# A change to a kernel

A Trainium2 kernel in raw Bass. Each change is traced through the code before it is run; then its result is given, and at the end why.

## The inputs

From the reference program:

~~~python
D_MODEL = 1024
BATCH = 1
SEQ = 512
DEPTH = 2
CHUNK = 64
D_MIX = D_MODEL
HEAD_DIM = 64
N_Q_HEADS = 8
N_KV_HEADS = 2
GQA_GROUP = N_Q_HEADS // N_KV_HEADS
D_ATTN = N_Q_HEADS * HEAD_DIM
D_KV = N_KV_HEADS * HEAD_DIM
WINDOW = 128
WINDOW_CHUNKS = WINDOW // CHUNK
ROPE_THETA = 10000.0
D_LRU = D_MIX - D_ATTN
LRU_BLOCKS = 8
LRU_BLOCK_DIM = D_LRU // LRU_BLOCKS
LRU_CONV_WIDTH = 4
LRU_C = 8.0
D_IN_PROJ = D_ATTN + 2 * D_KV + 2 * D_LRU
D_FF = 3 * D_MODEL
FFN_CONV_WIDTH = 3
N_MOD = 6
NORM_EPS = 1e-6
MASK_VALUE = -1e30
kernel_name = "hybrid_swa_sink_rglru_convffn_sandwich_adaln"
~~~

The reference program's inputs, by name, type and shape:

~~~text
x: float32 [1, 512, 1024]
c: float32 [1, 1024]
positions: int32 [1, 512]
ada_w: float32 [2, 1024, 6144]
ada_b: float32 [2, 6144]
mix_pre_g: float32 [2, 1024]
mix_post_g: float32 [2, 1024]
w_in: float32 [2, 1024, 1792]
attn_sinks: float32 [2, 8]
lru_conv_w: float32 [2, 4, 512]
lru_conv_b: float32 [2, 512]
lru_w_a: float32 [2, 8, 64, 64]
lru_b_a: float32 [2, 512]
lru_w_x: float32 [2, 8, 64, 64]
lru_b_x: float32 [2, 512]
lru_lambda: float32 [2, 512]
grp_g_attn: float32 [2, 512]
grp_g_lru: float32 [2, 512]
w_out: float32 [2, 1024, 1024]
ffn_pre_g: float32 [2, 1024]
ffn_post_g: float32 [2, 1024]
ffn_w_up: float32 [2, 1024, 6144]
ffn_conv_w: float32 [2, 3, 6144]
ffn_conv_b: float32 [2, 6144]
ffn_w_down: float32 [2, 3072, 1024]
~~~

## The kernel

This version passes the check below. Parts that the changes do not touch are left out, as marked.

~~~python
import numpy as np
import concourse.bass as bass
from concourse import mybir
from contextlib import ExitStack
P = 128
DEPTH, SEQ, D = 2, 512, 1024
CHUNK, HD, NQ, NKV = 64, 64, 8, 2
D_ATTN, D_LRU = 512, 512
DFF = 3072
EPS = 1e-6
MASK = -1e30
THETA = 10000.0
KT = D // P
AT, LT = D_ATTN // P, D_LRU // P
QT = SEQ // P
PAIRS = DFF // P
GROUPS = PAIRS // KT
PROJ = ["k"] + ["q"] * AT + ["v"] + ["x"] * LT + ["g"] * LT
NPROJ = len(PROJ)
NOUT = KT
GSTEP = 3 * KT
NCH = NPROJ + NOUT + GROUPS * GSTEP
NMOD = 6
CONVW = 4
# ... lines 25 to 52 left out
        self.sem, self.n, self.marks = sem, 0, 0
# ... lines 54 to 57 left out
GRP = 6
SLOTS_W = 6
PE_SHIFT = (1, 3, 5, 7)
SLAB = GRP * P
HALF = SEQ // 2
BACK = 2
def build(nc, A):
# ... lines 65 to 67 left out
    with ctx:
# ... lines 69 to 78 left out
        def sem(name):
            return ctx.enter_context(nc.semaphore(name))
# ... lines 81 to 84 left out
        I = sb("I", [P, 4, SEQ])
# ... lines 86 to 103 left out
        ones = sb("ones", [P, P])
        ident = sb("ident", [P, P])
        R = sb("R", [P, 4, SEQ])
# ... lines 107 to 122 left out
        ps = ctx.enter_context(nc.psum_tensor("ps", [P, 8 * SEQ], fp32))
        def bank(b, n=1):
            return ps[:, b * SEQ:(b + n) * SEQ]
        def xt(j):
            return x[:, j * SEQ:(j + 1) * SEQ]
        def yt(j):
            return y[:, j * SEQ:(j + 1) * SEQ]
# ... lines 130 to 150 left out
        RING = [n for n in range(DEPTH * NCH) if n not in SIDE]
        def ring_next(n, ahead):
            at_ = RING.index(n) + ahead
# ... lines 154 to 174 left out
        def block_pair(n, kt):
            if n < GRP:
                at_ = slice(kt * SLAB + n * P, kt * SLAB + (n + 1) * P)
# ... lines 178 to 205 left out
        last_sq = sqo[0:2]
# ... lines 207 to 211 left out
        chunk_done, half_done = sem("chunk_done"), sem("half_done")
# ... lines 213 to 225 left out
        ssq_ready, cols_ready, sd_ready = sem("ssq_ready"), sem("cols_ready"), sem("sd_ready")
        rs_ready, rb_ready = sem("rs_ready"), sem("rb_ready")
        post_summed, post_cols, post_sd = sem("post_summed"), sem("post_cols"), sem("post_sd")
        post_rs, post_rb = sem("post_rs"), sem("post_rb")
        fac_ready, last_ready, y_scaled = sem("fac_ready"), sem("last_ready"), sem("y_scaled")
        x_half, xsq_ready, x_summed = sem("x_half"), sem("xsq_ready"), sem("x_summed")
        x_cols, x_sd, x_rs, x_rb = sem("x_cols"), sem("x_sd"), sem("x_rs"), sem("x_rb")
        sq_ready, sq_used = sem("sq_ready"), sem("sq_used")
# ... lines 234 to 239 stand in the diff
        swap_ready, v_pad = sem("swap_ready"), sem("v_pad")
        gate_mm, gates_done, aT_ready, b2_ready = sem("gate_mm"), sem("gates_done"), sem("aT_ready"), sem("b2_ready")
        root_ready, gated_ready, drive_ready = sem("root_ready"), sem("gated_ready"), sem("drive_ready")
# ... lines 243 to 245 left out
        gelu_ready, l_ready, lsq_ready = sem("gelu_ready"), sem("l_ready"), sem("lsq_ready")
        out_copied = sem("out_copied")
        p_base, p_taps, p_gelu, p_mul = sem("p_base"), sem("p_taps"), sem("p_gelu"), sem("p_mul")
        pair_hi, dn_half = sem("pair_hi"), sem("dn_half")
# ... lines 250 to 257 left out
        def pair_done(l, stage, h, i):
            if h == 0:
                return half_done, halves_before(l, stage) + i + 1
            first = [0, NPROJ, FFN0, NCH - GRP][stage]
# ... lines 262 to 267 stand in the diff
        POST_BANK = [1, 7]
        X_BANK = [6, 7]
        def norm_half(l, k, h):
            return 2 * (2 * l + k) + h + 1
        def folded(l, k, h):
            return h == 0 or (k == 1 and l == DEPTH - 1)
# ... lines 274 to 283 left out
        def two_heads(two, w):
            first = two * 2 * SEQ + w * P
            return y[:, first:first + P]
        def turned(j, n, h):
            first = j // 2 * 2 * SEQ + h * SEQ + j % 2 * CHUNK
            step = 2 * SEQ - CHUNK if j % 2 else CHUNK
            if n == 1:
                rows = y[:, first:first + SEQ].rearrange("p (w m q) -> p w m q", w=4, m=2)
# ... lines 292 to 307 left out
        FIRST_X = PROJ.index("x")
# ... lines 309 to 341 left out
        def _(sp):
# ... lines 343 to 358 left out
            def refill(n):
# ... lines 360 to 364 left out
                else:
                    sp.wait_ge(chunk_done, ring_next(n, -SLOTS_W) + 1)
# ... lines 367 to 387 left out
            for l in range(DEPTH):
                for i in range(NCH):
# ... lines 390 to 393 left out
                    if i in (NPROJ - 1, NCH - KT - 1):
                        first = l * NCH + (NPROJ + NOUT if i == NPROJ - 1 else NCH) - 2
                        sp.wait_ge(chunk_done, l * NCH + i + 1)
# ... lines 397 to 400 left out
            for q in range(2):
                sp.wait_ge(x_half, halves + q + 1)
                sp.dma_start(out4[:, 4 * q:4 * q + 4, part_of(0)], x4[:, 4 * q:4 * q + 4, part_of(0)]).then_inc(stored, 16)
            for q in range(4):
                sp.wait_ge(x_half, halves + 2 + q + 1)
                sp.dma_start(out4[:, 2 * q:2 * q + 2, part_of(1)], x4[:, 2 * q:2 * q + 2, part_of(1)]).then_inc(stored, 16)
            sp.wait_ge(stored, 16 * 6)
        @block.gpsimd
        def _(pool):
# ... lines 410 to 425 left out
            def link(ins):
                W.mark(ins)
                pool.wait_ge(pool_self, W.n)
# ... lines 429 to 454 left out
            pool.wait_ge(o_mm, QT)
# ... lines 456 to 465 left out
        def _(act):
# ... lines 467 to 476 left out
            def sd_step(m, src, dim, groups=1):
                act.wait_ge(cols_ready, m + 1)
                nc.scalar.activation(sd8[:, 0:groups * QT], src[:, 0:groups * QT], ACT.Sqrt, bias=eps,
                                     scale=1.0 / dim).then_inc(sd_ready, 1)
            def square(l, k, s, src):
                if s >= 2 or l or k:
                    act.wait_ge(sq_used, add_no(l, k, s) - 2)
                nc.scalar.activation(sqb[add_no(l, k, s) % 2], src, ACT.Square).then_inc(sq_ready, 1)
            def post_root(l, k, h):
                at_ = slice(2 * h, 2 * h + 2)
                act.wait_ge(post_cols, norm_half(l, k, h))
                sums = bank(STAT_BANK[h])[:, 0:2]
                if k == 0:
                    nc.scalar.activation(sdp[:, at_], sums, ACT.Sqrt, scale=1.0 / D).then_inc(post_sd, 1)
# ... lines 491 to 496 left out
            def x_root(l, k, h):
                act.wait_ge(x_cols, norm_half(l, k, h))
                nc.scalar.activation(sdx[:, 2 * h:2 * h + 2], bank(STAT_BANK[h])[:, 2:4], ACT.Sqrt, bias=eps,
                                     scale=1.0 / D).then_inc(x_sd, 1)
            def hi_half(l, k, h, j):
                bias = mod[:, l * NMOD + 3, :] if k == 0 else mod[:, (l + 1) * NMOD, :]
                act.wait_ge(tmp_ready, h_ready(l, k, h, j))
                if j >= 4 and h == 0:
                    act.wait_ge(chunk_done, l * NCH + (NPROJ + NOUT if k == 0 else NCH))
                nc.scalar.activation(hH[:, j, part_of(h)], yt(j)[:, part_of(h)], ACT.Identity,
                                     bias=bias[:, j:j + 1], scale=1.0).then_inc(hi_ready, 1)
# ... lines 508 to 524 left out
            def rope_tables():
# ... lines 526 to 531 left out
                nc.scalar.activation(cosT[:, :], cosT[:, :], ACT.Identity, bias=ones[:, 0:1],
                                     scale=-2.0).then_inc(rope_ready, 1)
            for kt in range(KT):
# ... lines 535 to 540 left out
                nc.scalar.activation(hH[:, kt, :], rt(kt), ACT.Identity, bias=mod[:, 0, kt:kt + 1],
                                     scale=1.0).then_inc(hi_ready, 1)
            split_step(GRP)
            def in_swaps(l, h, i):
                if i < 2:
                    cols = slice(0, 2 * HALF)
                else:
                    cols = slice(0, HALF)
                act.wait_ge(*pair_done(l, IN_, h, i))
                if rope_no(l, h, i) > 2:
                    act.wait_ge(rope_done, rope_no(l, h, i) - 2)
                if i == 2:
                    if h == 0:
                        act.wait_ge(v_pad, l + 1)
                    nc.scalar.activation(vT[:, CHUNK + h * HALF:CHUNK + (h + 1) * HALF],
                                         pair_bank(h, i)[:, HALF:2 * HALF], ACT.Copy).then_inc(v_copied, 1)
                for q4 in range(4):
                    o = q4 ^ 1
                    last = nc.scalar.activation(swaps[rope_no(l, h, i) % 2][32 * q4:32 * q4 + 32, cols],
                                                pair_bank(h, i)[32 * o:32 * o + 32, cols], ACT.Copy)
                last.then_inc(swap_ready, 1)
            for l in range(DEPTH):
                B = l * NCH
                par_l = par[:, l, :]
                def x_bias(j):
                    act.wait_ge(chunk_done, B + FIRST_X + j + 1)
                    nc.scalar.activation(xc[:, j, :], bank(in_bank(FIRST_X + j)), ACT.Identity, bias=pcol(l, "lcb", j),
                                         scale=pcol(l, "lcw", (CONVW - 1) * LT + j)).then_inc(x_base, 1)
# ... lines 569 to 596 left out
                def decays(j):
# ... lines 598 to 601 left out
                    nc.scalar.activation(R[:, j, :], R[:, j, :], ACT.Tanh, bias=half_log,
                                         scale=half_log).then_inc(aT_ready, 1)
# ... lines 604 to 857 left out
                for g in range(GROUPS):
                    for c in range(GRP if g == 0 else 0, 2 * KT):
# ... lines 860 to 867 left out
                        act.wait_ge(chunk_done, n + 1)
                        col = g * KT + p + (c % 2) * PAIRS
                        nc.scalar.activation(
                            R[:, c % 4, :], bank(up_bank(u)), ACT.Identity,
                            bias=par_l[:, COLS["fcb"] + col:COLS["fcb"] + col + 1],
                            scale=pcol(l, "fcw", 2 * 2 * PAIRS + col)).then_inc(f_base, 1)
                        if c % 2:
                            act.wait_ge(f_mul, f_no(l, u) // 2)
                            nc.scalar.activation(mH[:, p, :], I[:, 2 + p % 2, :], ACT.Copy).then_inc(act_hi, 1)
# ... lines 877 to 882 left out
                D0 = B + down_no(GROUPS - 1, 0)
                N0 = B + NCH
                def scale(j, part):
                    if l == DEPTH - 1:
                        nc.scalar.activation(scaled[j // 4][:, j % 4, part], yt(j)[:, part], ACT.Copy,
                                             scale=fac[:, l, 3, j:j + 1]).then_inc(y_scaled, 1)
# ... lines 889 to 893 left out
                split_step(D0 + 6)
                split_step(D0 + 7)
                if l == DEPTH - 1:
                    act.wait_ge(fac_ready, 2 * l + 2)
                scale(0, slice(0, SEQ))
                scale(1, slice(0, SEQ))
                def down_squares(h, i):
                    act.wait_ge(dn_half, l * 6 + 3 * h + i + 1)
                    src = y4[:, 2 + 2 * i:4 + 2 * i, part_of(h)]
                    two = lambda t: t.rearrange("p (j t) -> p j t", j=2)
                    if i == 0:
                        nc.scalar.activation(two(sum_of[h]), src, ACT.Square)
                    elif i == 1:
                        s = 1 + h
                        act.wait_ge(sq_used, add_no(l, 1, s) - 2)
                        nc.scalar.activation(two(sqb[add_no(l, 1, s) % 2]), src, ACT.Square).then_inc(sq_ready, 1)
                    else:
                        nc.scalar.activation(two(last_sq[h]), src, ACT.Square).then_inc(last_ready, 1)
                    scale(2 + 2 * i, part_of(h))
                    scale(3 + 2 * i, part_of(h))
                split_step(N0)
                down_squares(0, 0)
                split_step(N0 + 1)
                down_squares(0, 1)
# ... lines 918 to 925 stand in the diff
                split_step(N0 + 2)
                x_squares(l, 1, 0, 0)
                split_step(N0 + 3)
# ... lines 929 to 931 left out
                hi_half(l, 1, 0, 0)
                hi_half(l, 1, 0, 1)
                down_squares(1, 2)
                hi_half(l, 1, 0, 2)
                hi_half(l, 1, 0, 3)
                hi_half(l, 1, 0, 4)
                post_root(l, 1, 1)
                hi_half(l, 1, 0, 5)
                split_step(N0 + 4)
                hi_half(l, 1, 0, 6)
                hi_half(l, 1, 0, 7)
# ... lines 943 to 957 stand in the diff
            V = Tally(dve_self)
            TT, TS, STT = nc.vector.tensor_tensor, nc.vector.tensor_scalar, nc.vector.scalar_tensor_tensor
            def self_wait():
                dve.wait_ge(dve_self, V.n)
            def link(ins):
                V.mark(ins)
                self_wait()
            def lo_chunk(n):
                if n is None or n >= DEPTH * NCH:
                    return
                dve.wait_ge(w_hi, w_no(n))
                TT(low_of(n), raw_of(n), high_of(n).bitcast(fp32), ALU.subtract).then_inc(w_lo, 1)
# ... lines 970 to 990 left out
            def factors(l, which):
# ... lines 992 to 996 left out
                elif which == 1:
                    TT(fac[:, l, which, :], m, g, ALU.mult).then_inc(fac_ready, 1)
# ... lines 999 to 1001 left out
            def add_square(l, k, s, h):
                dve.wait_ge(sq_ready, add_no(l, k, s))
                TT(sum_of[h], sum_of[h], sqb[add_no(l, k, s) % 2], ALU.add).then_inc(sq_used, 1)
                dve.wait_ge(sq_used, add_no(l, k, s))
            def all_added(l, k, h):
                if folded(l, k, h):
                    first = sum_of[h][:, 0:HALF]
# ... lines 1009 to 1012 left out
            def post_recip(l, k, h):
                dve.wait_ge(post_sd, norm_half(l, k, h))
                at_ = slice(2 * h, 2 * h + 2)
                nc.vector.reciprocal(rsp[:, at_], sdp[:, at_]).then_inc(post_rs, 1)
            def x_update(l, k, h, q):
                dve.wait_ge(post_rb, norm_half(l, k, h))
                if k == 0:
                    dve.wait_ge(out_copied, l * KT + 4 * h + 4)
                xs, ys = x4[:, 4 * q:4 * q + 4, part_of(h)], y4[:, 4 * q:4 * q + 4, part_of(h)]
                rb = bank(POST_BANK[h])[:, 0:HALF]
                final = k == 1 and l == DEPTH - 1
                if final:
                    ys = scaled[q][:, :, part_of(h)]
# ... lines 1026 to 1033 left out
                if final and h:
                    for j in range(2):
                        two = slice(2 * j, 2 * j + 2)
                        TT(xs[:, two, :], xs[:, two, :], ys[:, two, :], ALU.add).then_inc(x_half, 1)
                else:
                    TT(xs, xs, ys, ALU.add).then_inc(x_half, 1)
            def x_fold(l, k, h, q):
                dve.wait_ge(xsq_ready, 2 * (norm_half(l, k, h) - 1) + q + 1)
                TT(xsq[q][:, 0:2 * HALF], xsq[q][:, 0:2 * HALF], xsq[q][:, 2 * HALF:], ALU.add).then_inc(x_summed, 1)
            def x_recip(l, k, h):
                dve.wait_ge(x_sd, norm_half(l, k, h))
                at_ = slice(2 * h, 2 * h + 2)
                nc.vector.reciprocal(rsx[:, at_], sdx[:, at_]).then_inc(x_rs, 1)
            def tmp_half(l, k, h, j):
                gains = fac[:, l, 2, :] if k == 0 else fac[:, l + 1, 0, :]
                dve.wait_ge(x_rb, norm_half(l, k, h))
                dve.wait_ge(x_half, 2 * (norm_half(l, k, h) - 1) + j // 4 + 1)
                STT(out=yt(j)[:, part_of(h)], in0=xt(j)[:, part_of(h)], scalar=gains[:, j:j + 1],
                    in1=bank(X_BANK[h])[:, 0:HALF], op0=ALU.mult, op1=ALU.mult).then_inc(tmp_ready, 1)
            def lo_half(l, k, h, j):
                bias = mod[:, l * NMOD + 3, :] if k == 0 else mod[:, (l + 1) * NMOD, :]
                dve.wait_ge(hi_ready, h_ready(l, k, h, j))
                STT(out=hL[:, j, part_of(h)], in0=yt(j)[:, part_of(h)], scalar=bias[:, j:j + 1],
                    in1=hi_of(hL)[:, j, part_of(h)], op0=ALU.add, op1=ALU.subtract).then_inc(lo_ready, 1)
# ... lines 1058 to 1063 left out
            TT(csil, craw, ctmp, ALU.mult).then_inc(csil_ready, 1)
# ... lines 1065 to 1073 left out
            for h in range(1, 4):
                dve.wait_ge(presq_ready, h + 1)
                TT(scr[:, :], scr[:, :], presq[h], ALU.add).then_inc(presq_used, 1)
                dve.wait_ge(presq_used, h)
            TT(ssq, scr[:, 0:SEQ], scr[:, SEQ:2 * SEQ], ALU.add).then_inc(ssq_ready, 1)
# ... lines 1079 to 1082 left out
            for kt in range(KT):
# ... lines 1084 to 1088 left out
                if kt == 0:
                    dve.wait_ge(sd_ready, 1)
                    nc.vector.reciprocal(rs8[:, 0:QT], sd8[:, 0:QT]).then_inc(rs_ready, 1)
# ... lines 1092 to 1107 left out
                TT(mod[:, 0, kt:kt + 1], sums, bias_col(0, kt, 1), ALU.add).then_inc(shift_ready, 1)
                dve.wait_ge(slab_hi, kt + 1)
                TT(slab_of(wL, kt), slab_of(raw, kt), slab_of(wH, kt).bitcast(fp32), ALU.subtract).then_inc(slab_lo, 1)
# ... lines 1111 to 1119 left out
            def rope(l, h, i):
                wide = 2 if i < 2 else 1
                cols = slice(0, wide * HALF)
                r = rope_no(l, h, i)
                t1 = [scr[:, SEQ:SEQ + wide * HALF], R[:, 3, 0:wide * HALF]][r % 2]
                t2 = swaps[r % 2][:, cols]
                turn = lambda table: table[:, part_of(h)].unsqueeze(1).broadcast_to([P, wide, HALF])
                both = lambda t: t.rearrange("p (j t) -> p j t", j=wide)
                dve.wait_ge(swap_ready, r)
                V.mark(TT(both(t1), both(pair_bank(h, i)[:, cols]), turn(cosT), ALU.mult))
                link(TT(both(t2), both(t2), turn(sinT), ALU.mult))
                if i == 0:
                    TT(kd[:, CHUNK + h * HALF:CHUNK + (h + 1) * HALF], t1[:, 0:HALF], t2[:, 0:HALF], ALU.add)
                    windows = lambda t: t[:, HALF:].rearrange("p (w q) -> p w q", w=4)
                    TT(turned(0, 1, h), windows(t1), windows(t2), ALU.add).then_inc(rope_done, 1)
                elif i == 1:
                    windows = lambda t: t.rearrange("p (j w q) -> p j w q", j=2, w=4)
                    TT(turned(1, 2, h), windows(t1), windows(t2), ALU.add).then_inc(rope_done, 1)
                else:
                    windows = lambda t: t.rearrange("p (w q) -> p w q", w=4)
                    TT(turned(3, 1, h), windows(t1), windows(t2), ALU.add).then_inc(rope_done, 1)
            for l in range(DEPTH):
                B = l * NCH
# ... lines 1143 to 1151 left out
                def softmax(t):
                    m8, e8 = mx[t % 2], es[t % 2]
                    sink = par_l[:, COLS["sink"]:COLS["sink"] + NQ]
                    dve.wait_ge(s_mm, l * QT + t + 1)
# ... lines 1156 to 1162 left out
                    TT(e8, sink, m8, ALU.add).then_inc(s_sub, 1)
                def normalise(t):
                    sc = scores[t % 2].rearrange("p (s k) -> p s k", s=NQ)
                    e8, d8 = es[t % 2], den[t % 2]
                    dve.wait_ge(s_exp, l * QT + t + 1)
                    link(TT(d8, d8, e8, ALU.add))
                    link(nc.vector.reciprocal(d8, d8))
                    TT(sc, sc, d8.unsqueeze(2).broadcast_to([P, NQ, P]), ALU.mult).then_inc(p_ready, 1)
                def taps(j):
                    acc = bank(in_bank(FIRST_X + j))
                    dve.wait_ge(x_base, l * LT + j + 1)
                    for k in range(CONVW - 2, -1, -1):
                        back = CONVW - 1 - k
                        ins = STT(out=xc[:, j, back:], in0=acc[:, 0:SEQ - back],
# ... lines 1177 to 1180 left out
                    ins.then_inc(taps_done, 1)
# ... lines 1182 to 1188 left out
                def gated(j):
                    dve.wait_ge(gates_done, l * LT + j + 1)
                    STT(out=I[:, j, :], in0=I[:, j, :], scalar=1.0, in1=xc[:, j, :],
                        op0=ALU.add, op1=ALU.mult).then_inc(gated_ready, 1)
                def drive(j):
                    dve.wait_ge(root_ready, l + 1)
                    dve.wait_ge(gated_ready, l * LT + j + 1)
                    TT(I[:, j, :], I[:, j, :], R[:, j, :], ALU.mult).then_inc(drive_ready, 1)
                def scan(j):
                    dve.wait_ge(drive_ready, l * LT + j + 1)
                    nc.vector.tensor_tensor_scan(yt(AT + j), Adec[:, j, :], I[:, j, :], 0.0,
                                                 ALU.mult, ALU.add).then_inc(scan_done, 1)
                def product(j):
# ... lines 1202 to 1206 left out
                    TT(yt(AT + j), yt(AT + j), xc[:, j, :], ALU.mult).then_inc(l_ready, 1)
                def attn_low(t):
                    dve.wait_ge(attn_hi, l * QT + t + 1)
                    at_ = slice(t * P, (t + 1) * P)
                    for j in range(AT):
# ... lines 1212 to 1217 stand in the diff
                    TT(ratio, sd8[:, 0:QT], rs8[:, QT:2 * QT], ALU.mult).then_inc(rs_ready, 1)
                    V.mark(STT(out=eps_a, in0=sd8[:, 0:QT], scalar=EPS * D, in1=sd8[:, 0:QT], op0=ALU.mult, op1=ALU.mult))
                def lru_scaled(j):
                    dve.wait_ge(rb_ready, l + 2)
                    STT(out=yt(AT + j), in0=yt(AT + j), scalar=pcol(l, "g_lru", j), in1=bank(7),
                        op0=ALU.mult, op1=ALU.mult).then_inc(lru_tmp, 1)
                def lru_low(j):
                    dve.wait_ge(lru_hi, lru_no(l, j))
                    TT(mL[:, AT + j, :], yt(AT + j), mH[:, AT + j, :].bitcast(fp32), ALU.subtract).then_inc(lru_lo, 1)
                O0 = B + NPROJ
                if l == 0:
# ... lines 1229 to 1236 left out
                    rope(l, 0, 0)
                    rope(l, 0, 1)
                    mod_unit(19)
                    rope(l, 0, 2)
# ... lines 1241 to 1291 left out
                    drive(3)
                    scan(2)
                    product(1)
                    product(2)
# ... lines 1296 to 1302 stand in the diff
                    lru_scaled(1)
                    lru_scaled(2)
                    lru_scaled(3)
                    lru_low(0)
# ... lines 1307 to 1310 left out
                else:
                    rope(l, 1, 0)
# ... lines 1313 to 1316 left out
                    rope(l, 1, 1)
                    rope(l, 1, 2)
# ... lines 1319 to 1357 left out
                    scan(2)
                    lo_chunk(O0 + 4)
                    product(2)
# ... lines 1361 to 1367 stand in the diff
                    lru_scaled(2)
                    lru_low(0)
                    lru_low(1)
# ... lines 1371 to 1376 left out
                def pair_taps(h, p):
                    dve.wait_ge(p_base, l * 6 + 3 * h + p + 1)
                    at_ = h * HALF
                    for back in (1, BACK):
                        for c in (2 * p, 2 * p + 1):
                            col = p + (c % 2) * PAIRS
                            w = pcol(l, "fcw", (2 - back) * 2 * PAIRS + col)
                            buf, acc = R[:, c % 4, :], pair_bank(h, p)[:, (c % 2) * HALF:(c % 2 + 1) * HALF]
                            if h:
                                V.mark(STT(out=buf[:, at_:at_ + back], in0=edge[:, c, BACK - back:BACK], scalar=w,
                                           in1=buf[:, at_:at_ + back], op0=ALU.mult, op1=ALU.add))
                            ins = STT(out=buf[:, at_ + back:at_ + HALF], in0=acc[:, 0:HALF - back], scalar=w,
                                      in1=buf[:, at_ + back:at_ + HALF], op0=ALU.mult, op1=ALU.add)
# ... lines 1390 to 1396 left out
                    ins.then_inc(p_taps, 1)
# ... lines 1398 to 1402 left out
                def pair_low(h, p):
# ... lines 1404 to 1407 left out
                    ins = TT(mL[:, p, part_of(h)], I[:, 2 + p % 2, part_of(h)], mH[:, p, part_of(h)].bitcast(fp32),
                             ALU.subtract)
                    if h:
                        ins.then_inc(act_lo, 1)
# ... lines 1412 to 1490 left out
                for g in range(GROUPS):
                    for c in range(GRP if g == 0 else 0, 2 * KT):
# ... lines 1493 to 1497 left out
                        buf, acc = R[:, c % 4, :], bank(up_bank(u))
# ... lines 1499 to 1504 left out
                        if c % 2:
                            dve.wait_ge(f_gelu, f_no(l, u) // 2)
                            dve.wait_ge(f_taps, f_no(l, u))
                            TT(I[:, 2 + p % 2, :], I[:, p % 2, :], buf, ALU.mult).then_inc(f_mul, 1)
# ... lines 1509 to 1515 left out
                    for j in range(KT):
                        n = B + down_no(g, j)
                        dve.wait_ge(chunk_done, n + 1)
                        acc = bank(4 + j % 2)
                        if g == 0:
                            nc.vector.tensor_copy(yt(j), acc).then_inc(dn_read, 1)
                        else:
                            TT(yt(j), acc, yt(j), ALU.add).then_inc(dn_read, 1)
                        lo_chunk(ring_next(n, SLOTS_W - 1))
                        units(down_no(g, j))
                D0 = B + down_no(GROUPS - 1, 0)
                N0 = B + NCH
                last_l = l == DEPTH - 1
                def down_full(j):
                    dve.wait_ge(chunk_done, D0 + j + 1)
                    TT(yt(j), bank(4 + j % 2), yt(j), ALU.add).then_inc(dn_read, 1)
                def down_half(h, i):
                    dve.wait_ge(*pair_done(l, DOWN_, h, i))
                    ys = y4[:, 2 + 2 * i:4 + 2 * i, part_of(h)]
                    TT(ys, pair_bank(h, i).rearrange("p (j t) -> p j t", j=2), ys, ALU.add).then_inc(dn_half, 1)
                down_full(0)
                lo_chunk(D0 + 5)
                down_full(1)
                lo_chunk(D0 + 6)
                lo_chunk(D0 + 7)
                factors(l, 3)
                dve.wait_ge(sq_ready, add_no(l, 1, 0))
                TT(sum_full, sum_full, sqb[add_no(l, 1, 0) % 2], ALU.add).then_inc(sq_used, 1)
                dve.wait_ge(sq_used, add_no(l, 1, 0))
                lo_chunk(N0)
                down_half(0, 0)
                lo_chunk(N0 + 1)
                down_half(0, 1)
                add_square(l, 1, 1, 0)
                all_added(l, 1, 0)
                down_half(0, 2)
                if last_l:
                    post_recip(l, 1, 0)
                    down_half(1, 0)
                    x_update(l, 1, 0, 0)
                    down_half(1, 1)
# ... lines 1557 to 1563 stand in the diff
                    continue
                factors(l + 1, 0)
                post_recip(l, 1, 0)
                down_half(1, 0)
# ... lines 1568 to 1570 left out
                down_half(1, 1)
# ... lines 1572 to 1580 left out
                down_half(1, 2)
# ... lines 1582 to 1607 left out
                lo_half(l, 1, 1, 1)
                tmp_half(l, 1, 1, 3)
                lo_half(l, 1, 1, 2)
# ... lines 1611 to 1624 stand in the diff
            def mm(out, a, b, start, stop, **kw):
                return nc.tensor.matmul(out, a, b, start=start, stop=stop, **kw)
            def tile_products(acc, n, hi_, lo_, ready=None, midway=None):
                pe.wait_ge(w_lo, w_no(n))
                for kt in range(KT):
# ... lines 1630 to 1632 left out
                    if ready:
                        hi_sem, hi_value, lo_sem, lo_value = ready(kt)
                        pe.wait_ge(hi_sem, hi_value)
                        mm(acc, a, hi_[:, kt, :], kt == 0, False)
                        mm(acc, al, hi_[:, kt, :], False, False)
                        pe.wait_ge(lo_sem, lo_value)
                        last = mm(acc, a, lo_[:, kt, :], False, kt == KT - 1)
                        continue
                    mm(acc, a, hi_[:, kt, :], kt == 0, False)
                    mm(acc, a, lo_[:, kt, :], False, False)
                    last = mm(acc, al, hi_[:, kt, :], False, kt == KT - 1)
                last.then_inc(chunk_done, 1)
            def pair_mm(out, a, b, start, stop):
                return nc.tensor.matmul(out, a, b, start=start, stop=stop, skip_group_check=True)
            def half_products(acc, n, h, hi_, lo_, kts, opens, closes, ready=None):
                for kt in kts:
                    a, al = block_pair(n, kt)
                    first = opens and kt == kts[0]
# ... lines 1651 to 1665 left out
            def finish(last, h, c):
                if h:
                    last.then_inc(chunk_done, 1)
# ... lines 1669 to 1726 left out
            def norm_cols():
# ... lines 1728 to 1730 left out
                last.then_inc(cols_ready, 1)
            def part_mm(out, a, b, start, stop):
                return nc.tensor.matmul(out, a, b, start=start, stop=stop, skip_group_check=True)
            def half_sums(h, at_, src, opens, closes, parts=2):
                for t in range(2):
                    for g in range(parts):
                        first = g * HALF + t * P
# ... lines 1738 to 1745 left out
            def post_early(l, k, h):
                pe.wait_ge(post_summed, norm_half(l, k, h))
# ... lines 1748 to 1750 left out
                if k == 1 and not folded(l, k, h):
                    for t in range(2):
                        first = h * HALF + t * P
                        part_mm(bank(STAT_BANK[h])[:, t:t + 1], sum_full[:, first:first + P], ones[:, 0:1],
                                False, False)
            def post_final(l, k, h):
                pe.wait_ge(last_ready, norm_half(l, k, h))
                half_sums(h, 0, last_sq[h], False, True).then_inc(post_cols, 1)
            def post_spread(l, k, h):
                pe.wait_ge(post_rs, norm_half(l, k, h))
                half_spread(POST_BANK[h], h, rsp).then_inc(post_rb, 1)
            def x_early(l, k, h):
                pe.wait_ge(x_summed, 2 * norm_half(l, k, h) - 1)
                half_sums(h, 2, xsq[0], True, False)
            def x_final(l, k, h):
                pe.wait_ge(x_summed, 2 * norm_half(l, k, h))
                half_sums(h, 2, xsq[1], False, True).then_inc(x_cols, 1)
            def x_spread(l, k, h):
                pe.wait_ge(x_rs, norm_half(l, k, h))
# ... lines 1770 to 1797 left out
            for l in range(DEPTH):
                B = l * NCH
# ... lines 1800 to 1812 left out
                def values(h):
                    pe.wait_ge(v_copied, 2 * l + h + 1)
                    pe.wait_ge(rope_done, rope_no(l, h, 2) if h == 0 else rope_no(l, h, 0))
                    for w in range(4):
                        first = (4 * h + w) * CHUNK
# ... lines 1818 to 1820 left out
                def scores_mm(t):
                    pe.wait_ge(rope_done, rope_no(l, t // 2, 2))
                    if t:
                        pe.wait_ge(s_exp, l * QT + t)
                    for half in range(2):
                        w = (2 * t + half) * CHUNK
                        for two in range(AT // 2):
                            for kv in range(NKV):
                                at_, s = HD * kv, score_tile(half, kv, two)
# ... lines 1830 to 1833 left out
                def probs_transposed(t):
                    pe.wait_ge(p_ready, l * QT + t + 1)
                    if t == 0:
                        pe.wait_ge(rope_done, (l + 1) * GRP)
                    else:
                        pe.wait_ge(attn_lo, l * QT + t)
# ... lines 1840 to 1843 left out
                def outputs_mm(t):
                    pe.wait_ge(pt_copied, l * QT + t + 1)
# ... lines 1846 to 1855 left out
                def in_tile(i, part):
# ... lines 1857 to 1863 left out
                    acc = bank(in_bank(i))
# ... lines 1865 to 1869 left out
                    if part:
                        last.then_inc(chunk_done, 1)
                O0, U0 = B + NPROJ, B + FFN0
                lru_ready = lambda kt: (lru_hi, lru_no(l, kt - AT), lru_lo, lru_no(l, kt - AT))
                def attn_products(h, c):
                    if c == 0:
                        if h == 0:
                            pe.wait_ge(s_exp, (l + 1) * QT)
                            pe.wait_ge(gates_done, (l + 1) * LT)
                        pe.wait_ge(attn_hi, l * QT + 2 * h + 2)
                        pe.wait_ge(attn_lo, l * QT + 2 * h + 2)
# ... lines 1881 to 1883 left out
                def open_cols():
                    pe.wait_ge(g_copied, l * LT + LT - 1)
                    mm(bank(6)[:, 0:2 * QT], nil[:, :], nil[:, 0:2 * QT], True, False)
                def attn_cols(t, final=False):
                    pe.wait_ge(o_squared, l * QT + t + 1)
                    for j in range(AT):
                        last = mm(bank(6)[:, t:t + 1], sqo[t][:, j * P:(j + 1) * P], ones[:, 0:1], False,
                                  final and j == AT - 1)
                    if final:
                        last.then_inc(cols_ready, 1)
                def lru_cols(j, final=False):
                    pe.wait_ge(lsq_ready, l * LT + j + 1)
                    for t in range(QT):
                        last = mm(bank(6)[:, QT + t:QT + t + 1], I[:, j, t * P:(t + 1) * P], ones[:, 0:1], False,
# ... lines 1898 to 1903 stand in the diff
                    in_tile(6, 1)
                    in_tile(7, 0)
                    in_tile(7, 1)
# ... lines 1907 to 1938 left out
                    attn_products(0, 2)
                    attn_cols(1)
                    attn_products(0, 3)
# ... lines 1942 to 1954 stand in the diff
                    attn_products(1, 2)
                    attn_products(1, 3)
                    attn_products(1, 4)
                    attn_products(1, 5)
                else:
# ... lines 1960 to 1993 left out
                    attn_cols(0)
                    probs_transposed(3)
                    attn_products(0, 1)
# ... lines 1997 to 2011 stand in the diff
                    attn_products(1, 2)
                    attn_products(1, 3)
                    attn_products(1, 4)
                    attn_products(1, 5)
                for h in range(2):
                    if h:
                        post_early(l, 0, 0)
                    for c in range(GRP):
                        acc, n = pair_acc(h, c // 2, c), O0 + c
                        split = KT - 1 if h and c == 1 else AT
                        if split > AT:
                            half_products(acc, n, h, mH, mL, range(AT, split), False, False)
                            post_spread(l, 0, 0)
                        last = half_products(acc, n, h, mH, mL, range(split, KT), False, c % 2 == 1,
                                             lru_ready if h == 0 and c == 0 else None)
                        finish(last, h, c)
                        if h and c == 0:
                            post_final(l, 0, 0)
                        if h and c == GRP - 1:
                            x_early(l, 0, 0)
                    for c in range(GRP, NOUT):
                        acc, n = pair_acc(h, c // 2, c), O0 + c
# ... lines 2034 to 2076 left out
                D0 = B + down_no(GROUPS - 1, 0)
                for h in range(2):
                    for c in range(2, KT):
                        i = c // 2 - 1
                        if h == 0:
                            pe.wait_ge(w_lo, w_no(D0 + c))
                            if c == 2:
                                pe.wait_ge(f_taps, f_no(l, 2 * PAIRS - 1))
# ... lines 2085 to 2090 stand in the diff
                        half_products(acc, n, h, mH, mL, range(split), True, False)
                        if h and c == 2:
                            post_final(l, 1, 0)
                        if h and c == 6 and l + 1 < DEPTH:
                            x_early(l, 1, 0)
                        if h and c == 7 and l + 1 < DEPTH:
                            x_spread(l, 1, 0)
                        last = half_products(acc, n, h, mH, mL, range(split, KT), False, True)
                        finish(last, h, c)
                        if h and c == 2:
                            post_spread(l, 1, 0)
                        if h and c == 6 and l + 1 < DEPTH:
                            x_final(l, 1, 0)
                if l + 1 < DEPTH:
# ... lines 2105 to 2111 stand in the diff
    return np.swapaxes(a.reshape(*a.shape[:-1], a.shape[-1] // P, P), -1, -2)
def kernel(**inputs):
    import concourse.bacc as bacc
    from concourse.bass_utils import run_bass_kernel_spmd
    a = {k: np.asarray(v) for k, v in inputs.items()}
    L = DEPTH
# ... lines 2118 to 2189 left out
~~~

## The check

Each version is built for the chip and then run in the instruction-level simulator with its race detector on. The run must end, and the outputs must be finite and agree with the reference within bounds. A version can fail by a data race, a semaphore race, a deadlock, NaN or inf, wrong values, a read of memory that it has not written, or a refusal by the build. The simulator fills memory that was never written with NaN and refuses most reads of bytes that still belong to an earlier tile.

## Change 1, to the kernel above

~~~diff
--- before.py
+++ after.py
@@ -234,6 +234,7 @@
         tmp_ready, hi_ready, lo_ready = sem("tmp_ready"), sem("hi_ready"), sem("lo_ready")
         scan_done = sem("scan_done")
         attn_hi, attn_lo = sem("attn_hi"), sem("attn_lo")
+        lru_folded = sem("lru_folded")
         lru_tmp, lru_hi, lru_lo = sem("lru_tmp"), sem("lru_hi"), sem("lru_lo")
         x_base, taps_done, rope_done = sem("x_base"), sem("taps_done"), sem("rope_done")
         v_copied, g_copied = sem("v_copied"), sem("g_copied")
@@ -262,6 +263,8 @@
             return chunk_done, l * NCH + first + 2 * i + 2
         def pair_bank(h, i):
             return bank([[0, 1, 2, 6], [3, 4, 5, 7]][h][i])
+        def last_acc(c):
+            return bank(5 if c == KT - 2 else 2)[:, 0:HALF]
         def part_of(h):
             return slice(h * HALF, (h + 1) * HALF)
         STAT_BANK = [0, 4]
@@ -918,8 +921,14 @@
                 down_squares(0, 2)
                 post_root(l, 1, 0)
                 if l == DEPTH - 1:
-                    for i in range(3):
+                    for i in range(2):
                         down_squares(1, i)
+                    for c in (KT - 2, KT - 1):
+                        at_ = (c % 2) * HALF
+                        act.wait_ge(dn_half, l * 6 + 6 + c % 2)
+                        nc.scalar.activation(last_sq[1][:, at_:at_ + HALF], yt(c)[:, part_of(1)],
+                                             ACT.Square).then_inc(last_ready, 1)
+                        scale(c, part_of(1))
                     post_root(l, 1, 1)
                     continue
                 down_squares(1, 0)
@@ -943,15 +952,11 @@
                 split_step(N0 + 5)
                 x_squares(l, 1, 1, 0)
                 x_squares(l, 1, 1, 1)
+                in_swaps(l + 1, 0, 0)
                 x_root(l, 1, 1)
-                for j in range(4):
+                for j in range(KT):
                     hi_half(l, 1, 1, j)
-                in_swaps(l + 1, 0, 0)
-                hi_half(l, 1, 1, 4)
-                hi_half(l, 1, 1, 5)
                 in_swaps(l + 1, 0, 1)
-                hi_half(l, 1, 1, 6)
-                hi_half(l, 1, 1, 7)
                 in_swaps(l + 1, 0, 2)
         @block.vector
         def _(dve):
@@ -1212,6 +1217,13 @@
                         last = STT(out=mL[:, j, at_], in0=bank(O_BANK)[:, j * P:(j + 1) * P], scalar=pcol(l, "g_attn", j),
                                    in1=mH[:, j, at_].bitcast(fp32), op0=ALU.mult, op1=ALU.subtract)
                     last.then_inc(attn_lo, 1)
+                def lru_fold(j):
+                    dve.wait_ge(lsq_ready, l * LT + j + 1)
+                    ins = TT(I[:, 0, :], I[:, 0, :], I[:, j, :], ALU.add)
+                    if j < LT - 1:
+                        link(ins)
+                    else:
+                        ins.then_inc(lru_folded, 1)
                 def ratio_step():
                     dve.wait_ge(sd_ready, l + 2)
                     link(nc.vector.reciprocal(rs8[:, 0:2 * QT], sd8[:, 0:2 * QT]))
@@ -1296,7 +1308,10 @@
                     lo_chunk(O0 + 5)
                     scan(3)
                     product(3)
+                    lru_fold(1)
                     attn_low(3)
+                    lru_fold(2)
+                    lru_fold(3)
                     ratio_step()
                     mod_unit(30)
                     lru_scaled(0)
@@ -1361,7 +1376,10 @@
                     scan(3)
                     product(3)
                     lo_chunk(O0 + 5)
+                    lru_fold(1)
                     attn_low(3)
+                    lru_fold(2)
+                    lru_fold(3)
                     ratio_step()
                     lru_scaled(0)
                     lru_scaled(1)
@@ -1557,7 +1575,10 @@
                     x_update(l, 1, 0, 1)
                     add_square(l, 1, 2, 1)
                     all_added(l, 1, 1)
-                    down_half(1, 2)
+                    for c in (KT - 2, KT - 1):
+                        dve.wait_ge(chunk_done, D0 + c + 1)
+                        ys = yt(c)[:, part_of(1)]
+                        TT(ys, last_acc(c), ys, ALU.add).then_inc(dn_half, 1)
                     post_recip(l, 1, 1)
                     x_update(l, 1, 1, 0)
                     x_update(l, 1, 1, 1)
@@ -1611,14 +1632,14 @@
                 tmp_half(l, 1, 1, 4)
                 lo_half(l, 1, 1, 3)
                 tmp_half(l, 1, 1, 5)
-                rope(l + 1, 0, 0)
                 lo_half(l, 1, 1, 4)
                 tmp_half(l, 1, 1, 6)
                 lo_half(l, 1, 1, 5)
                 tmp_half(l, 1, 1, 7)
-                rope(l + 1, 0, 1)
                 lo_half(l, 1, 1, 6)
                 lo_half(l, 1, 1, 7)
+                rope(l + 1, 0, 0)
+                rope(l + 1, 0, 1)
                 rope(l + 1, 0, 2)
         @block.tensor
         def _(pe):
@@ -1898,6 +1919,12 @@
                                   final and t == QT - 1)
                     if final:
                         last.then_inc(cols_ready, 1)
+                def lru_total():
+                    pe.wait_ge(lru_folded, l + 1)
+                    for t in range(QT):
+                        last = mm(bank(6)[:, QT + t:QT + t + 1], I[:, 0, t * P:(t + 1) * P], ones[:, 0:1], False,
+                                  t == QT - 1)
+                    last.then_inc(cols_ready, 1)
                 if l == 0:
                     first_group()
                     in_tile(6, 0)
@@ -1942,13 +1969,10 @@
                     probs_transposed(3)
                     attn_cols(2)
                     outputs_mm(3)
-                    lru_cols(0)
                     attn_cols(3)
                     attn_products(0, 4)
-                    lru_cols(1)
                     attn_products(0, 5)
-                    lru_cols(2)
-                    lru_cols(3, True)
+                    lru_total()
                     attn_products(1, 0)
                     attn_products(1, 1)
                     norm_spread(1 + l, 7, ratio)
@@ -1997,15 +2021,12 @@
                     attn_products(0, 2)
                     attn_cols(1)
                     outputs_mm(3)
-                    lru_cols(0)
                     attn_products(0, 3)
-                    lru_cols(1)
                     attn_cols(2)
                     attn_products(0, 4)
                     attn_cols(3)
-                    lru_cols(2)
-                    lru_cols(3, True)
                     attn_products(0, 5)
+                    lru_total()
                     attn_products(1, 0)
                     norm_spread(1 + l, 7, ratio)
                     attn_products(1, 1)
@@ -2085,6 +2106,9 @@
                         elif c == 4:
                             pe.wait_ge(dn_read, dn_no(l, GROUPS - 1, 1))
                         acc, n = pair_acc(h, i, c), D0 + c
+                        if l == DEPTH - 1 and h and c >= KT - 2:
+                            acc = last_acc(c)
+                            pe.wait_ge(dn_half, l * 6 + 3)
                         split = KT // 2 + 1 if h and c == 2 else KT // 2
                         if h and c == 2:
                             post_early(l, 1, 0)
@@ -2105,7 +2129,13 @@
                     next_group(B + NCH, l, 1, statistics(1))
                 else:
                     post_early(l, 1, 1)
-                    post_final(l, 1, 1)
+                    for c in range(2):
+                        pe.wait_ge(last_ready, norm_half(l, 1, 1) + c)
+                        for t in range(2):
+                            first = c * HALF + t * P
+                            last = part_mm(bank(STAT_BANK[1])[:, t:t + 1], last_sq[1][:, first:first + P],
+                                           ones[:, 0:1], False, c == 1)
+                    last.then_inc(post_cols, 1)
                     post_spread(l, 1, 1)
 def columns(a):
     a = np.asarray(a)
~~~

### Trace

1. Hunks in order.
- Semaphore `lru_folded` is added.
- `last_acc(c)`: bank 5 for c=6, bank 2 for c=7, columns 0:256.
- ACT, last layer: `down_squares(1, 2)` becomes two single-tile squares into halves of `last_sq[1]`, each with `last_ready` and `scale`.
- ACT, layer 0 tail: `in_swaps(l + 1, 0, 0)` moves ahead of `x_root`; the other two swaps follow all eight `hi_half`.
- DVE `lru_fold(j)`: sums `I[:, 1..3, :]` into `I[:, 0, :]`; called in both layers around `attn_low(3)`.
- DVE, last layer: `down_half(1, 2)` becomes two adds from `last_acc`.
- DVE: `rope(l + 1, 0, 0)` and `rope(l + 1, 0, 1)` move after the last `lo_half`.
- PE: `lru_total()` replaces four `lru_cols`; in layer 1 it stands after `attn_products(0, 5)`.
- PE: last-layer c=6,7 use `last_acc` behind a `dn_half` wait; the closing column sums are split by c.

2. Counts of `dn_half`. Layer 0 gives 6. In layer 1, `down_half(0,0..2)` gives 7, 8, 9, `down_half(1,0)` 10, `down_half(1,1)` 11, the new adds 12 and 13. ACT waits `l * 6 + 6 + c % 2`: 12 for c=6, 13 for c=7. `down_squares(1, 1)` waits 6+3+1+1=11. PE waits `l * 6 + 3` = 9, the read of bank 2 by `down_half(0, 2)`. All agree, and DVE is the only incrementer.

3. Is bank 2 free for c=7? Its earlier contents are pair (0,2), read by the add that raises `dn_half` to 9. The statistic banks are 0 and 4, the spread banks 1 and 7. Bank 5 was last read by `down_full(1)`; the `dn_read` wait at c=4 comes earlier in PE order. The output is 256 columns, the same size as the pair half. The Trainium skill says a first matmul clears bits over the whole bank; c=6 and c=7 now lie in different banks, so neither affects the other. PE writing bank 2 while DVE reads bank 5 is no collision.

4. Does the PE wait for 9 close a cycle? DVE reaches `down_half(0, 2)` after `add_square(l, 1, 1, 0)`, which needs ACT `down_squares(0, 1)`, which needs `dn_half` 8, which needs only h=0 products. PE has finished those before h=1. No cycle.

5. `chunk_done` for the two adds: `D0 + c + 1`. The old pair wait was `l * NCH + NCH - GRP + 2*2 + 2`, the end of the layer. With 8 down chunks, D0 = B+NCH-8, so c=7 gives B+NCH, the same value, and c=6 one less, raised by `finish` when h=1. The add has one PSUM and one SBUF input, which is legal for VectorE.

6. `last_ready`: `norm_half(1,1,1)` = 2*3+1+1 = 8. Seven increments precede; c=6 brings 8, c=7 brings 9. PE waits 8 then 9, reading columns 0:256 and then 256:512, matching `at_ = (c % 2) * HALF`. While PE reads the first half ACT writes the second, so no bytes overlap. Four products reach columns 0 and 1 of bank 4, accumulating after `post_early`; `post_cols` rises once. Earlier PE reads of `last_sq[1]` precede ACT's passage through `post_root(1, 0, 1)`. `scale(6)` and `scale(7)` keep their order and count, so `y_scaled` has the same total.

7. Fold chain. `lru_fold(1)` waits `lsq_ready` l*4+2, so tiles 0 and 1 hold squares. Its `link` marks the instruction and waits on `dve_self`, so `lru_fold(2)` reads a finished sum; likewise `lru_fold(3)`, whose completion raises `lru_folded`. PE waits l+1: 1 in layer 0, 2 in layer 1. The Trainium skill warns that the drain does not make a same-engine read after write safe; here the two semaphore waits cover both dependent reads.

8. Can later writers of `I` overrun the fold? DVE's reads of tiles 1 to 3 finish before `lru_folded`, PE waits on it, and PE's read of tile 0 finishes before `cols_ready`. ACT's `sd_step` waits on `cols_ready`. So any writer formerly ordered after the final `lru_cols` remains ordered. `cols_ready` still rises once per layer, and `sd_step`'s m+1 agrees.

9. Accumulation in bank 6: `open_cols` starts columns 0:8 with zeros, `attn_cols` adds to 0:4, `lru_total` adds to 4:8 with start False. All four `attn_cols` precede it in both layers. The sum over four tiles followed by a product with ones equals the four products, apart from rounding.

10. Does a fold wait hold up what its own input needs? `lru_fold(1)` stands before `attn_low(3)`. ACT's square of tile 1 needs `product(1)`, already issued on DVE. PE's `outputs_mm(3)` follows `probs_transposed(3)`, which needs `attn_lo` from t=2 only. `attn_products(0, 5)` needs low chunk O0+5, and the printed layer contexts issue `lo_chunk(O0 + 5)` before the fold. ACT's exact order around the squares is left out; no printed dependence leads from a tile square back to `attn_low(3)`.

11. Dropped early waits: `attn_products(0, 4)` in layer 0 no longer follows `lsq_ready` 1, and layer 1 loses two. The wait at c=0 covers `s_exp` and `gates_done`, and bank 2 takes c=4 and c=5 in unchanged order. h=1 products wait for `attn_hi` and `attn_lo` at their full counts. Nothing printed relied on the lost waits.

12. Rope placement. `turned` writes into `y`, which `hi_half` and `lo_half` read. Formerly rope 0 came after `lo_half` 3. Now it follows `lo_half` 7, itself after `hi_ready` of tile 7, and the `link` in `rope` waits on `dve_self` before the write, so all reads of `y` precede it. This is stricter than before. `in_swaps` i=2 waits for rope 0; rope 0 waits for `lo_half` 7, which waits for `hi_half` 7, ahead of that swap on ACT. No cycle.

13. The earlier swap. `in_swaps(l + 1, 0, 0)` waits on pair 0 of the next group's `half_done` before ACT issues `x_root(l, 1, 1)`. Could PE sit in `x_spread(l, 1, 1)` before finishing pair 0? That would be a cycle: `x_spread` needs `x_rs`, `x_recip`, `x_sd`, `x_root`. The order is in `next_group` and `statistics`, left out. Pair 0 itself needs h=0 activations, whose `hi_half` calls stand earlier on ACT, and low chunks N0 and N0+1, issued earlier on DVE. The printed lines show no cycle, but do not exclude one.

14. Same move, memory: does `swaps` share bytes with `xsq`, which PE may still read before `x_cols`? Both definitions are left out. The other swap ordering, `rope_done` of two ropes earlier, is met by layer 0's ropes. This stays a residual risk with no printed evidence against the code.

15. Weighing. The last-layer split, the counts and the fold close on printed lines. The riskiest new access is PE's write of bank 2 for c=7, closed by `pe.wait_ge(dn_half, l * 6 + 3)`. What remains is the swap ahead of `x_root`, first as a possible deadlock and second as a possible race on swap bytes; neither follows from printed code. The forecast is a pass.

Verdict before the run: it passes the check (chance of passing: 77 in 100).

### Result

The version passed the check.

## Why change 1 passed

A near version failed with a data race:

~~~text
PsumBankConflict: PSUM bank conflict (core 0): DVE READ(ps) and the earlier PE WRITE(ps) both use PSUM bank 5, partitions 0-31, and nothing orders them: the earlier instruction is PE instruction #6200 and engine DVE is only synchronized with PE instructions through #6176.
Prior Instruction I-11603 :  PE Matmult out=[dt.float32@ps_set+2816:[[4096, 128], [1, 256]]] in=[dt.float32r@sb_mH_49_set+3840:[[4096, 128], [1, 256]], dt.float32r@sb_hL_59_set+2944:[[4096, 128], [1, 128]]] start_tensor_calc=False stop_tensor_calc=True tile_size=(128, 128) tile_position=(0, 0)  update:S[chunk_done]++1
[cut]
~~~

From that version to this one:

~~~diff
--- before.py
+++ after.py
@@ -264,4 +264,6 @@
         def pair_bank(h, i):
             return bank([[0, 1, 2, 6], [3, 4, 5, 7]][h][i])
+        def last_acc(c):
+            return bank(5 if c == KT - 2 else 2)[:, 0:HALF]
         def part_of(h):
             return slice(h * HALF, (h + 1) * HALF)
@@ -1577,5 +1579,5 @@
                         dve.wait_ge(chunk_done, D0 + c + 1)
                         ys = yt(c)[:, part_of(1)]
-                        TT(ys, pair_bank(1, 2)[:, (c % 2) * HALF:(c % 2 + 1) * HALF], ys, ALU.add).then_inc(dn_half, 1)
+                        TT(ys, last_acc(c), ys, ALU.add).then_inc(dn_half, 1)
                     post_recip(l, 1, 1)
                     x_update(l, 1, 1, 0)
@@ -2105,4 +2107,7 @@
                             pe.wait_ge(dn_read, dn_no(l, GROUPS - 1, 1))
                         acc, n = pair_acc(h, i, c), D0 + c
+                        if l == DEPTH - 1 and h and c >= KT - 2:
+                            acc = last_acc(c)
+                            pe.wait_ge(dn_half, l * 6 + 3)
                         split = KT // 2 + 1 if h and c == 2 else KT // 2
                         if h and c == 2:
~~~

The easiest place to break is the last layer's final pair. `down_half(1, 2)` read both halves after one pair wait; now each column tile is added as soon as its own `chunk_done` arrives, so DVE adds c=6 while PE is still multiplying for c=7. If both lie in one PSUM bank, the two engines meet there.

That is the near version's state: both tiles used `pair_bank(1, 2)`, which is `bank` 5. Its message reports DVE reading bank 5 against a PE write to `ps_set+2816`, that is 5 × 512 + 256, the second half, with PE's `chunk_done` update. The reader is likely the c=6 add; the message does not print it. Different columns do not help: the PSUM page says two engines on one bank and quadrant collide whatever the address.

This version keeps c=6 in bank 5 and moves c=7 to bank 2 with `return bank(5 if c == KT - 2 else 2)[:, 0:HALF]`, on both the PE and DVE side. Bank 2 last held pair (0, 2); `pe.wait_ge(dn_half, l * 6 + 3)` waits for value 9 in layer 1, raised by that pair's add in `down_half(0, 2)`, so the new write follows the old read.

The trace in hindsight. The forecast was right. Step 3 decided it: it separates c=6 and c=7 by bank and closes "PE writing bank 2 while DVE reads bank 5 is no collision", with step 2 supplying the counts: 9 for the bank-2 release, 12 and 13 for the squares.

One count is false, without effect on the verdict: step 11 says that layer 1 loses two early waits, but the diff drops all four `lru_cols` waits ahead of `attn_products(0, 5)` there, and in layer 0 `attn_products(0, 5)` also loses the wait for `lsq_ready` 2. Recounted: layer 1's `dn_half` runs 7 to 13; `norm_half(1,1,1)` is 8; `D0 + 7 + 1` is B+NCH.

Steps 13 and 14 rested on left-out lines (`next_group`, `statistics`, the definitions of `swaps` and `xsq`) and stayed open; the pass settles both for the simulator. Step 10 left the order of ACT's squares unseen, step 8 the later writers of `I`; the pass settles those likewise. No run here shows the chip.

To carry over. When a wait for a pair of accumulators is split so that one is read while TensorE still writes the other, check that the two lie in different PSUM banks, not merely different columns, and that the borrowed bank's last reader is waited for.
